# A change to a kernel

A Trainium2 kernel in Tile for eight cores. Each change is traced through the code before it is run; then its result is given, and at the end why.

## The inputs

From the reference program:

~~~python
D_MODEL = 1024
BATCH = 1
SEQ = 1024
DEPTH = 1
CHUNK = 64
Q_BLOCK = 128
EPS = 1e-6
CONV_CH = D_MODEL
CONV_WIDTH = 31
MLA_HEADS = 8
QK_NOPE = 128
QK_ROPE = 64
V_DIM = 128
Q_LORA = D_MODEL // 4
KV_LORA = D_MODEL // 4
ROPE_THETA = 10000.0
PEER_HEADS = 8
PEER_KEYS = 128
PEER_EXPERTS = PEER_KEYS * PEER_KEYS
PEER_QDIM = 256
PEER_TOPK = 16
TOKEN_BLOCK = 128
IN_SIZES = (CONV_CH, CONV_CH, Q_LORA, KV_LORA, QK_ROPE, D_MODEL, D_MODEL)
IN_COLS = sum(IN_SIZES)
IN_SPLITS = [int(i) for i in np.cumsum(IN_SIZES)[:-1]]
kernel_name = "hybrid_conformer_mla_peer_block"
_drawn_inputs = setup_float32
def setup_float32(seed: int = 0) -> dict:
    key = jax.random.key(0)
    ks = jax.random.split(key, 24)
    def nrm(k, shape, scale):
        return jax.random.normal(k, shape, dtype=jnp.float32) * scale
    def gain(k, shape):
        return 1.0 + nrm(k, shape, 0.02)
    L = DEPTH
    return {
        "x": nrm(ks[0], (BATCH, SEQ, D_MODEL), 1.0),
        "norm_mix_g": gain(ks[1], (L, D_MODEL)),
        "w_in": nrm(ks[2], (L, D_MODEL, IN_COLS), D_MODEL ** -0.5),
        "b_gate": nrm(ks[3], (L, 2, D_MODEL), 0.02),
        "conv_dw": nrm(ks[4], (L, CONV_WIDTH, CONV_CH), CONV_WIDTH ** -0.5),
        "conv_dw_b": nrm(ks[5], (L, CONV_CH), 0.02),
        "conv_ln_g": gain(ks[6], (L, CONV_CH)),
        "conv_ln_b": nrm(ks[7], (L, CONV_CH), 0.02),
        "conv_w_pw": nrm(ks[8], (L, CONV_CH, D_MODEL), CONV_CH ** -0.5),
        "q_norm_g": gain(ks[9], (L, Q_LORA)),
        "w_q_up": nrm(ks[10], (L, Q_LORA, MLA_HEADS * (QK_NOPE + QK_ROPE)), Q_LORA ** -0.5),
        "kv_norm_g": gain(ks[11], (L, KV_LORA)),
        "w_kv_up": nrm(ks[12], (L, KV_LORA, MLA_HEADS * (QK_NOPE + V_DIM)), KV_LORA ** -0.5),
        "mla_w_o": nrm(ks[13], (L, MLA_HEADS * V_DIM, D_MODEL), (MLA_HEADS * V_DIM) ** -0.5),
        "w_out": nrm(ks[14], (L, D_MODEL, D_MODEL), D_MODEL ** -0.5),
        "norm_ffn_g": gain(ks[15], (L, D_MODEL)),
        "peer_w_q": nrm(ks[16], (L, D_MODEL, PEER_HEADS * PEER_QDIM), D_MODEL ** -0.5),
        "peer_sub_keys": nrm(ks[17], (L, PEER_HEADS, 2, PEER_KEYS, PEER_QDIM // 2), (PEER_QDIM // 2) ** -0.5),
        "peer_u": nrm(ks[18], (L, PEER_EXPERTS, D_MODEL), D_MODEL ** -0.5),
        "peer_v": nrm(ks[19], (L, PEER_EXPERTS, D_MODEL), D_MODEL ** -0.5),
        "norm_final_g": gain(ks[20], (D_MODEL,)),
    }
def setup_float32(seed=0):
    import zlib
    import numpy as np
    out = dict(_drawn_inputs(seed))
    spreads = {}
    factors = {'norm_mix_g': 6.937,
     'b_gate': 8.0,
     'conv_dw_b': 4.627,
     'conv_ln_g': 7.296,
     'conv_ln_b': 8.0,
     'q_norm_g': 8.0,
     'kv_norm_g': 8.0,
     'norm_ffn_g': 8.0,
     'peer_w_q': 3.954,
     'peer_sub_keys': 3.959,
     'peer_u': 4.358,
     'peer_v': 3.944,
     'norm_final_g': 2.951}
    for name, (base, spread) in spreads.items():
        noise = np.random.default_rng([zlib.crc32(name.encode()), seed]).standard_normal(out[name].shape)
        drawn = base * np.exp(spread * noise) if base else spread * noise
        out[name] = __import__('jax').numpy.asarray(drawn.astype(out[name].dtype))
    for name, factor in factors.items():
        out[name] = (out[name] * factor).astype(out[name].dtype)
    return out
def setup_inputs():
    return {k: jnp.asarray(v).astype(jnp.bfloat16) for k, v in setup_float32(0).items()}
~~~

## The kernel

This version passes the check below.

~~~python
import math
from contextlib import ExitStack
import numpy as np
import concourse.bass as bass
from concourse import mybir
from concourse.kernels.custom_comms.mesh import (
    tile_mesh_allgather_device,
    tile_mesh_alltoall_device,
    tile_mesh_einops_device,
)
F32 = mybir.dt.float32
F16 = mybir.dt.float16
BF = mybir.dt.bfloat16
I32 = mybir.dt.int32
U32 = mybir.dt.uint32
AF = mybir.ActivationFunctionType
OP = mybir.AluOpType
GROUPS = [list(range(8))]
EPS = 1e-6
SEQ = 1024
NCAND = 54
NPE = 18
NDV = 5
CAND = [(0, 1, 0, 16), (1, 1, 16, 8), (2, 2, 24, 5), (4, 4, 34, 3), (8, 8, 46, 1)]
def input_shard_spec():
    m = ("core_a", "core_b", "hbm")
    return {
        "x": (None, m, None),
        "conv_dw": (None, None, m),
        "conv_dw_b": (None, m),
        "w_q_up": (None, None, m),
        "w_kv_up": (None, None, m),
        "peer_u": (None, m, None),
        "peer_v": (None, m, None),
    }
def _tables():
    pos = np.arange(SEQ, dtype=np.float32)
    inv = np.float32(10000.0) ** (-np.arange(0, 64, 2, dtype=np.float32) / np.float32(64))
    ang = pos[:, None] * inv[None, :].astype(np.float32)
    c, s = np.cos(ang).astype(np.float32), np.sin(ang).astype(np.float32)
    loc = np.concatenate([c, c, -s, s], axis=1)
    ct = np.concatenate([c.T] * 4, axis=0)
    st = np.concatenate([s.T] * 4, axis=0)
    ident = np.eye(128, dtype=np.float32)
    sel = np.zeros((128, 240), np.float32)
    for r in range(8):
        for p in range(16):
            sel[r * 16 + p, 112 + p] = 1.0
    return loc, np.ascontiguousarray(ct), np.ascontiguousarray(st), ident, sel
def kernel(tc, ins, outs):
    nc = tc.nc
    out = outs[0]
    loc_np, ct_np, st_np, id_np, sel_np = _tables()
    d_loc = nc.inline_tensor(loc_np, name="t_loc")
    d_ct = nc.inline_tensor(ct_np, name="t_ct")
    d_st = nc.inline_tensor(st_np, name="t_st")
    d_id = nc.inline_tensor(id_np, name="t_id")
    d_sel = nc.inline_tensor(sel_np, name="t_sel")
    pid = nc.partition_id()
    V, A, T, G, S = nc.vector, nc.scalar, nc.tensor, nc.gpsimd, nc.sync
    KB = 1024
    def bc(ap, shape):
        return ap.broadcast_to(shape)
    with ExitStack() as es:
        main = es.enter_context(tc.tile_pool(name="main", bufs=1))
        pers = es.enter_context(tc.tile_pool(name="pers", bufs=1))
        ps = es.enter_context(tc.tile_pool(name="ps", bufs=4, space=bass.MemoryType.PSUM))
        psb = es.enter_context(tc.tile_pool(name="psb", bufs=2, space=bass.MemoryType.PSUM))
        def at(off, shape, dt, name):
            return main.tile(shape, dt, name=name, offset=off)
        def mm1(name="mm"):
            return ps.tile([128, 512], F32, name=name, tag="mm")
        def mm1h(name="mmh", dt=F16):
            return ps.tile([128, 1024], dt, name=name, tag="mm")
        def mm2(name="big"):
            return psb.tile([128, 1024], F32, name=name, tag="big")
        early = es.enter_context(ExitStack())
        ep = early.enter_context(tc.tile_pool(name="ep", bufs=1))
        w_in = ins["w_in"][0]
        x = pers.tile([128, 1024], BF, name="x")
        S.dma_start(out=x[:], in_=ins["x"][0])
        gmix = at(84 * KB, [128, 1024], BF, "gmix")
        S.dma_start(out=gmix[:], in_=ins["norm_mix_g"][0:1, :].broadcast_to([128, 1024]))
        idf = pers.tile([128, 128], F32, name="idf")
        S.dma_start(out=idf[:], in_=d_id[:])
        wqkv = at(0, [128, 8, 576], BF, "wqkv")
        S.dma_start(out=wqkv[:], in_=w_in[:, 2048:2624].rearrange("(k p) c -> p k c", p=128))
        loc = at(13 * KB, [128, 128], F32, "loc")
        S.dma_start(out=loc[:], in_=d_loc[bass.ds(pid * 128, 128), :])
        gq = at(14 * KB, [128, 512], BF, "gq")
        S.dma_start(out=gq[:, 0:256], in_=ins["q_norm_g"][0:1, :].broadcast_to([128, 256]))
        S.dma_start(out=gq[:, 256:512], in_=ins["kv_norm_g"][0:1, :].broadcast_to([128, 256]))
        wab = at(9 * KB, [128, 2, 8, 128], BF, "wab")
        for j in range(2):
            S.dma_start(
                out=wab[:, j],
                in_=w_in[:, bass.ds(pid * 128 + j * 1024, 128)].rearrange("(k p) c -> p k c", p=128),
            )
        npow = pers.tile([128, 2], F32, name="npow")
        V.memset(npow[:], -0.5)
        warm = pers.tile([128, 2], F32, name="warm")
        A.activation(out=warm[:], in_=npow[:], func=AF.Exp)
        onesf = pers.tile([128, 128], F32, name="onesf")
        V.memset(onesf[:], 1.0)
        onesm = pers.tile([128, 128], F16, name="onesm")
        V.memset(onesm[:], 1.0 / 1024)
        onesb = pers.tile([128, 2], BF, name="onesb")
        V.memset(onesb[:], 1.0 / 1024)
        u = ep.tile([128, 30 + SEQ], F16, name="u")
        V.memset(u[:, 0:30], 0.0)
        def rstd_of(pool, ss, n, name, w=1, sl=slice(0, 128), eng=None):
            r = pool.tile([128, w], F32, name=name)
            (G if eng is None else eng).tensor_scalar(out=r[sl], in0=ss, scalar1=1.0 / n, scalar2=EPS, op0=OP.mult, op1=OP.add)
            r2 = pool.tile([128, w], F32, name=name + "p")
            G.tensor_tensor(out=r2[sl], in0=r[sl], in1=npow[sl, 0:w], op=OP.pow)
            return r2
        wz = at(96 * KB, [128, 512], F16, "wz")
        V.memset(wz[:], 0.0)
        wps = mm1("wps")
        for _ in range(11):
            T.matmul(wps[:], wz[:, 0:128], wz[:], start=True, stop=True)
        wide = ep.tile([128, 1024], F32, name="wide")
        ss = ep.tile([128, 1], F32, name="ss")
        A.activation(out=wide[:], in_=x[:], func=AF.Square, accum_out=ss[:])
        xg = at(80 * KB, [128, 1024], F32, "xg")
        V.tensor_tensor(out=xg[:], in0=x[:], in1=gmix[:], op=OP.mult)
        rs = rstd_of(ep, ss[:], 1024, "rs0")
        idh = pers.tile([128, 128], F16, name="idh")
        idb = pers.tile([128, 128], BF, name="idb")
        V.tensor_copy(out=idh[:], in_=idf[:])
        V.tensor_copy(out=idb[:], in_=idf[:])
        n = ep.tile([128, 1024], F32, name="n", tag="wide2")
        for b in range(2):
            V.tensor_scalar(
                out=n[:, b * 512 : b * 512 + 512], in0=xg[:, b * 512 : b * 512 + 512], scalar1=rs[:, 0:1], scalar2=None, op0=OP.mult
            )
        nhi = ep.tile([128, 8, 128], F16, name="nhi")
        nlo = ep.tile([128, 8, 128], F16, name="nlo", tag="nlo")
        for b in range(2):
            np_ = mm1("nps")
            for k in range(4):
                kk = b * 4 + k
                T.transpose(np_[:, k * 128 : (k + 1) * 128], n[:, kk * 128 : (kk + 1) * 128], idf[:])
            hv = nhi[:, b * 4 : b * 4 + 4, :].rearrange("p k t -> p (k t)")
            A.copy(out=hv, in_=np_[:])
            V.tensor_tensor(out=nlo[:, b * 4 : b * 4 + 4, :].rearrange("p k t -> p (k t)"), in0=np_[:], in1=hv, op=OP.subtract)
        ct = at(20 * KB, [128, 1024], F32, "ct")
        st = at(24 * KB, [128, 1024], F32, "st")
        nT = at(96 * KB, [128, 8, 1024], F16, "nT")
        tile_mesh_allgather_device(
            tc, nT[:], nhi[:].rearrange("p k t -> p (k t)"), "R p f -> S p R f", replica_groups=GROUPS, stream="a"
        )
        zqa, zqb = mm1("zqa"), mm1("zqb")
        for zp, c0, c1 in ((zqa, 0, 256), (zqb, 256, 576)):
            for h, nn in enumerate((nhi, nlo)):
                for k in range(8):
                    T.matmul(zp[:, 0 : c1 - c0], nn[:, k, :], wqkv[:, k, c0:c1], start=(k == 0 and h == 0), stop=(k == 7 and h == 1))
        atm = ep.tile([128, 640], F32, name="atm", tag="wide2")
        agq = at(16 * KB, [128, 512], F16, "agq")
        agk = at(17 * KB, [128, 640], F16, "agk")
        aq = at(112 * KB, [128, 8, 4, 128], F16, "aq")
        ak = at(120 * KB, [128, 8, 5, 128], F16, "ak")
        ss2 = ep.tile([128, 2], F32, name="ss2")
        A.activation(out=wide[:, 0:256], in_=zqa[:, 0:256], func=AF.Square, accum_out=ss2[:, 0:1])
        rsq = rstd_of(ep, ss2[:, 0:1], 256, "rsq")
        V.scalar_tensor_tensor(out=atm[:, 0:256], in0=zqa[:, 0:256], scalar=rsq[:, 0:1], in1=gq[:, 0:256], op0=OP.mult, op1=OP.mult)
        A.activation(out=wide[:, 256:512], in_=zqb[:, 0:256], func=AF.Square, accum_out=ss2[:, 1:2])
        rsk = rstd_of(ep, ss2[:, 1:2], 256, "rsk")
        ra = at(15 * KB, [128, 64], F32, "ra")
        rb = at(15 * KB + 512, [128, 64], F32, "rb")
        V.tensor_tensor(out=ra[:], in0=zqb[:, 256:320], in1=loc[:, 0:64], op=OP.mult)
        V.tensor_tensor(out=rb[:, 0:32], in0=zqb[:, 288:320], in1=loc[:, 64:96], op=OP.mult)
        V.tensor_tensor(out=rb[:, 32:64], in0=zqb[:, 256:288], in1=loc[:, 96:128], op=OP.mult)
        V.tensor_tensor(
            out=atm[:, 512:640].rearrange("p (b f) -> p b f", b=2), in0=bc(ra[:].unsqueeze(1), [128, 2, 64]),
            in1=bc(rb[:].unsqueeze(1), [128, 2, 64]), op=OP.add,
        )
        V.scalar_tensor_tensor(out=atm[:, 256:512], in0=zqb[:, 0:256], scalar=rsk[:, 0:1], in1=gq[:, 256:512], op0=OP.mult, op1=OP.mult)
        aps = mm1("aps")
        for k in range(2):
            T.transpose(aps[:, k * 128 : (k + 1) * 128], atm[:, k * 128 : (k + 1) * 128], idf[:])
        A.copy(out=agq[:, 0:256], in_=aps[:, 0:256])
        V.tensor_tensor(out=agq[:, 256:512], in0=aps[:, 0:256], in1=agq[:, 0:256], op=OP.subtract)
        tile_mesh_allgather_device(
            tc, aq[:].rearrange("p r a t -> p r (a t)"), agq[:], "R p f -> S p R f", replica_groups=GROUPS, stream="b"
        )
        aps2 = mm1("aps2")
        for k in (2, 3, 4):
            T.transpose(aps2[:, (k - 2) * 128 : (k - 1) * 128], atm[:, k * 128 : (k + 1) * 128], idf[:])
        A.copy(out=agk[:, 0:256], in_=aps2[:, 0:256])
        V.tensor_tensor(out=agk[:, 256:512], in0=aps2[:, 0:256], in1=agk[:, 0:256], op=OP.subtract)
        A.copy(out=agk[:, 512:640], in_=aps2[:, 256:384])
        V.tensor_tensor(out=agk[64:128, 512:640], in0=aps2[64:128, 256:384], in1=agk[64:128, 512:640], op=OP.subtract)
        tile_mesh_allgather_device(
            tc, ak[:].rearrange("p r a t -> p r (a t)"), agk[:], "R p f -> S p R f", replica_groups=GROUPS, stream="c"
        )
        rows = ep.tile([128, 128], BF, name="rows")
        V.memset(rows[:], 0.0)
        V.tensor_copy(out=rows[0:64, 0:1], in_=agk[0:64, 639:640])
        wq = ep.tile([128, 2, 192], BF, name="wq")
        wkv = ep.tile([128, 2, 256], BF, name="wkv")
        for t_ in (wq[0:1, 0, 0:1], wkv[0:1, 0, 0:1], ct[0:1, 0:1], st[0:1, 0:1]):
            V.tensor_copy(out=t_, in_=agk[64:65, 639:640])
        S.dma_start(out=wq[:], in_=ins["w_q_up"][0].rearrange("(k p) c -> p k c", p=128))
        S.dma_start(out=wkv[:], in_=ins["w_kv_up"][0].rearrange("(k p) c -> p k c", p=128))
        S.dma_start(out=rows[0:31, :], in_=ins["conv_dw"][0])
        S.dma_start(out=rows[31:32, :], in_=ins["conv_dw_b"][:, :])
        S.dma_start(out=rows[32:40, :], in_=ins["conv_ln_g"][0].rearrange("(k c) -> k c", k=8))
        S.dma_start(out=rows[40:48, :], in_=ins["conv_ln_b"][0].rearrange("(k c) -> k c", k=8))
        S.dma_start(out=rows[48:64, :], in_=ins["b_gate"][0].rearrange("a (k c) -> (a k) c", c=128))
        S.dma_start(out=ct[:], in_=d_ct[:])
        S.dma_start(out=st[:], in_=d_st[:])
        wq2 = ep.tile([128, 2, 2, 128], BF, name="wq2")
        V.tensor_copy(out=wq2[:, :, 0, 0:64], in_=wq[:, :, 128:192])
        V.tensor_copy(out=wq2[:, :, 0, 64:128], in_=wq[:, :, 128:192])
        for o in (0, 64):
            V.tensor_scalar(out=wq2[:, :, 1, o : o + 32], in0=wq[:, :, 160:192], scalar1=-1.0, scalar2=None, op0=OP.mult)
            V.tensor_copy(out=wq2[:, :, 1, o + 32 : o + 64], in_=wq[:, :, 128:160])
        ksb = ep.tile([128, 16, 128], BF, name="ksb")
        uraw = [at((64 + 8 * b) * KB, [128, 4, 1024], BF, f"uraw{b}") for b in range(4)]
        wg = at(32 * KB, [128, 8, 2048], BF, "wg")
        gffn = pers.tile([128, 1024], BF, name="gffn")
        gfin = pers.tile([128, 1024], BF, name="gfin")
        for t_ in [ksb[0:1, 0, 0:1], wg[0:1, 0, 0:1], gffn[0:1, 0:1], gfin[0:1, 0:1]] + [t[0:1, 0, 0:1] for t in uraw]:
            V.tensor_copy(out=t_, in_=ak[0:1, 0, 0, 0:1])
        S.dma_start(out=wg[:], in_=w_in[:, 2624:4672].rearrange("(k p) c -> p k c", p=128))
        for b in range(4):
            S.dma_start(out=uraw[b][:], in_=ins["peer_u"][0, b * 512 : (b + 1) * 512, :].rearrange("(i p) d -> p i d", p=128))
        S.dma_start(out=ksb[:], in_=ins["peer_sub_keys"][0].rearrange("h c k d -> k (h c) d"))
        for hf in range(2):
            pa, pb = mm1("pa"), mm1("pb")
            for j, p_ in ((1, pb), (0, pa)):
                for k in range(8):
                    T.matmul(p_[:], wab[:, j, k, :], nT[:, hf * 4 : hf * 4 + 4, k * 128 : (k + 1) * 128], start=(k == 0), stop=(k == 7))
            tb = ep.tile([128, 512], F32, name="tb", tag="wide")
            A.activation(out=tb[:], in_=pb[:], func=AF.Tanh, scale=0.5)
            V.scalar_tensor_tensor(
                out=u[:, 30 + hf * 512 : 30 + (hf + 1) * 512], in0=tb[:], scalar=1.0, in1=pa[:], op0=OP.add, op1=OP.mult
            )
        tp = mm1h("tp", BF)
        T.transpose(tp[:, 0:128], rows[:], idb[:])
        dwT = ep.tile([128, 31], F32, name="dwT")
        V.tensor_scalar(out=dwT[:], in0=tp[:, 0:31], scalar1=0.5, scalar2=None, op0=OP.mult)
        vec = ep.tile([128, 17], F32, name="vec")
        V.tensor_copy(out=vec[:], in_=tp[:, 31:48])
        dwb, lnT = vec[:, 0:1], vec[:, 1:17]
        diag = at(96 * KB, [128, NPE, 128], BF, "diag")
        for j in range(NPE):
            if j % 3 == 2:
                A.activation(out=diag[:, j, :], in_=idb[:], func=AF.Copy, scale=dwT[:, j : j + 1])
            else:
                V.tensor_scalar(out=diag[:, j, :], in0=idb[:], scalar1=dwT[:, j : j + 1], scalar2=None, op0=OP.mult)
        accp = at(101 * KB, [128, 1024], F32, "accp")
        accd = at(105 * KB, [128, 1024], F32, "accd")
        def side_taps():
            nd = NPE + NDV
            for j in range(nd, 31):
                if j == nd:
                    G.tensor_scalar(out=accp[:], in0=u[:, j : j + 1024], scalar1=dwT[:, j : j + 1], scalar2=dwb, op0=OP.mult, op1=OP.add)
                else:
                    pr = at((109 if j % 2 else 130) * KB, [128, 1024], F16, f"pr{j % 2}")
                    A.activation(out=pr[:], in_=u[:, j : j + 1024], func=AF.Copy, scale=dwT[:, j : j + 1])
                    G.tensor_tensor(out=accp[:], in0=accp[:], in1=pr[:], op=OP.add)
                yield
                i = NPE + j - nd
                if i < nd:
                    src = u[:, i : i + 1024]
                    if i == NPE:
                        V.tensor_scalar(out=accd[:], in0=src, scalar1=dwT[:, i : i + 1], scalar2=None, op0=OP.mult)
                    else:
                        V.scalar_tensor_tensor(out=accd[:], in0=src, scalar=dwT[:, i : i + 1], in1=accd[:], op0=OP.mult, op1=OP.add)
                    yield
            G.tensor_tensor(out=accp[:], in0=accp[:], in1=accd[:], op=OP.add)
        def two_pass(dst, lhs_of, src_of):
            first = True
            for k in range(2):
                for lo in range(2):
                    T.matmul(dst, lhs_of(k), src_of(k, lo), start=first, stop=(k == 1 and lo == 1))
                    first = False
        qk = at(132 * KB, [128, 2, 2, 1024], F16, "qk")
        qr = ep.tile([128, 2, 1024], F16, name="qr")
        v = ep.tile([128, 8, 128], F16, name="v")
        qa = ep.tile([128, 1024], F32, name="qa", tag="wide")
        qb = ep.tile([128, 1024], F32, name="qb", tag="wide2")
        for j, (dst, tab) in enumerate(((qa, ct), (qb, st))):
            p_ = mm2("qrp")
            for hf in range(2):
                two_pass(
                    p_[:, hf * 512 : (hf + 1) * 512], lambda k: wq2[:, k, j, :],
                    lambda k, lo: aq[:, hf * 4 : hf * 4 + 4, k + 2 * lo, :],
                )
            V.tensor_tensor(out=dst[:], in0=p_[:], in1=tab[:], op=OP.mult)
        for which, (w, src) in enumerate(((wq, aq), (wkv, ak))):
            p_ = mm2("qkp")
            for hf in range(2):
                two_pass(
                    p_[:, hf * 512 : (hf + 1) * 512], lambda k: w[:, k, 0:128],
                    lambda k, lo: src[:, hf * 4 : hf * 4 + 4, k + 2 * lo, :],
                )
            A.copy(out=qk[:, which, 0, :], in_=p_[:])
            V.tensor_tensor(out=qk[:, which, 1, :], in0=p_[:], in1=qk[:, which, 0, :], op=OP.subtract)
            if which == 0:
                V.tensor_tensor(out=qa[:], in0=qa[:], in1=qb[:], op=OP.add)
                A.copy(out=qr[:, 0, :], in_=qa[:])
                V.tensor_tensor(out=qr[:, 1, :], in0=qa[:], in1=qr[:, 0, :], op=OP.subtract)
        for b in range(2):
            vp = mm1("vp")
            for r in range(4):
                for k in range(2):
                    T.matmul(vp[:, r * 128 : (r + 1) * 128], ak[:, b * 4 + r, k, :], wkv[:, k, 128:256], start=(k == 0), stop=(k == 1))
            A.copy(out=v[:, b * 4 : b * 4 + 4, :].rearrange("p r t -> p (r t)"), in_=vp[:])
        wpw = at(32 * KB, [128, 8, 1024], BF, "wpw")
        wo = at(48 * KB, [128, 8, 1024], BF, "wo")
        wout = at(96 * KB, [128, 8, 1024], BF, "wout")
        wpq = at(64 * KB, [128, 8, 2048], BF, "wpq")
        ys = ep.tile([128, 8, 128], F16, name="ys")
        yr = ep.tile([128, 8, 128], F16, name="yr")
        thg = ep.tile([128, 16, 128], F16, name="thg")
        UT = [at(i * 2 * KB, [128, 8, 128], BF, f"UT{i}") for i in range(16)]
        def f_conv():
            cps = [mm1("cp"), mm1("cp")]
            for j in range(NPE):
                for hf in range(2):
                    T.matmul(cps[hf][:], diag[:, j, :], u[:, hf * 512 + j : hf * 512 + j + 512], start=(j == 0), stop=(j == NPE - 1))
                    if j == NPE - 1:
                        V.tensor_tensor(
                            out=ys[:, hf * 4 : hf * 4 + 4, :].rearrange("p r t -> p (r t)"), in0=cps[hf][:],
                            in1=accp[:, hf * 512 : hf * 512 + 512], op=OP.add,
                        )
                    yield
            tile_mesh_alltoall_device(tc, yr[:], ys[:], replica_groups=GROUPS, stream="b")
        keyT = pers.tile([128, 16, 128], BF, name="keyT")
        def f_keys():
            for b in range(2):
                kp = mm1h("kp", BF)
                for j in range(8):
                    T.transpose(kp[:, j * 128 : (j + 1) * 128], ksb[:, b * 8 + j, :], idb[:])
                A.copy(out=keyT[:, b * 8 : b * 8 + 8, :].rearrange("p a t -> p (a t)"), in_=kp[:])
                yield
        def f_gates():
            for m4 in range(4):
                gp = mm1("gp")
                for j in range(4):
                    m = m4 * 4 + j
                    o = gp[:, j * 128 : (j + 1) * 128]
                    T.matmul(o, rows[:], bc(idb[:, 48 + m : 49 + m], [128, 128]), start=True, stop=False)
                    for k in range(8):
                        T.matmul(o, wg[:, k, m * 128 : (m + 1) * 128], nhi[:, k, :], start=False, stop=(k == 7))
                        if k == 3:
                            yield
                    if j == 3:
                        A.activation(
                            out=thg[:, m4 * 4 : m4 * 4 + 4, :].rearrange("p a t -> p (a t)"), in_=gp[:], func=AF.Tanh, scale=0.5
                        )
                    yield
        def f_ut():
            for i in range(16):
                ur = uraw[i // 4][:, i % 4, :]
                up = mm1h("up", BF)
                for k in range(8):
                    T.transpose(up[:, k * 128 : (k + 1) * 128], ur[:, k * 128 : (k + 1) * 128], idb[:])
                    if k == 3:
                        yield
                (A.copy if i % 4 == 3 else V.tensor_copy)(out=UT[i][:].rearrange("p k e -> p (k e)"), in_=up[:])
                yield
        ysl = ep.tile([128, 8, 128], F16, name="ysl", tag="nlo")
        def f_ln():
            mup = mm1("mup")
            for k in range(8):
                T.matmul(mup[:, 0:128], onesm[:], yr[:, k, :], start=(k == 0), stop=(k == 7))
            yc = ep.tile([128, 8, 128], F32, name="yc", tag="wide")
            V.tensor_tensor(out=yc[:], in0=yr[:], in1=bc(mup[:, 0:128].unsqueeze(1), [128, 8, 128]), op=OP.subtract)
            ysq = ep.tile([128, 8, 128], BF, name="ysq", tag="ys")
            A.activation(out=ysq[:], in_=yc[:], func=AF.Square)
            for t_ in (wo, wout):
                V.tensor_copy(out=t_[0:1, 0, 0:1], in_=yr[0:1, 0, 0:1])
            S.dma_start(out=wo[:], in_=ins["mla_w_o"][0].rearrange("(k p) c -> p k c", p=128))
            S.dma_start(out=wout[:], in_=ins["w_out"][0].rearrange("(k p) c -> p k c", p=128))
            yield
            vap = mm1("vap")
            for k in range(8):
                T.matmul(vap[:, 0:1], ysq[:, k, :], onesb[:, 0:1], start=(k == 0), stop=(k == 7))
            vr = rstd_of(ep, vap[:, 0:1], 1.0, "vr", eng=V)
            dr = ep.tile([128, 128], F32, name="dr")
            V.tensor_scalar(out=dr[:], in0=idf[:], scalar1=vr[:, 0:1], scalar2=None, op0=OP.mult)
            yield
            vbp = mm1("vbp")
            T.matmul(vbp[:, 0:128], onesf[:], dr[:], start=True, stop=True)
            V.tensor_tensor(out=yc[:], in0=yc[:], in1=bc(vbp[:, 0:128].unsqueeze(1), [128, 8, 128]), op=OP.mult)
            for k in range(8):
                V.tensor_scalar(
                    out=yc[:, k, :], in0=yc[:, k, :], scalar1=lnT[:, k : k + 1], scalar2=lnT[:, 8 + k : 9 + k], op0=OP.mult, op1=OP.add
                )
            yt = ep.tile([128, 8, 128], F32, name="yt", tag="wide2")
            A.activation(out=yt[:], in_=yc[:], func=AF.Tanh, scale=0.5)
            V.scalar_tensor_tensor(out=ysl[:], in0=yt[:], scalar=1.0, in1=yc[:], op0=OP.add, op1=OP.mult)
            yield
        def f_all():
            conv, ut, gates, ln, side = f_conv(), f_ut(), f_gates(), f_ln(), side_taps()
            next(side)
            for _ in range(2 * NPE):
                if _ == 2 * NPE - 6:
                    for _z in side:
                        pass
                if _ % 2 == 0:
                    next(side, None)
                next(conv)
                yield
                if _ >= 12:
                    next(gates)
                    yield
            for _ in conv:
                pass
            cnt = 0
            for _ in gates:
                yield
                next(ut)
                yield
            S.dma_start(out=wpw[:], in_=ins["conv_w_pw"][0].rearrange("(k p) c -> p k c", p=128))
            for _ in ut:
                yield
                cnt += 1
                if cnt in (1, 8, 11):
                    next(ln)
            for _ in f_keys():
                yield
        gens = [f_all()]
        def fill(cnt):
            while cnt > 0 and gens:
                try:
                    next(gens[0])
                    cnt -= 1
                except StopIteration:
                    gens.pop(0)
        osend = ep.tile([128, 8, 128], F16, name="osend")
        scale = 1.0 / math.sqrt(192.0)
        stt = {}
        def scores(i):
            L = (i + 1) * 128
            sp = mm2("sp")
            qs = slice(i * 128, (i + 1) * 128)
            for c0 in range(0, L, 512):
                c1 = min(L, c0 + 512)
                nr = (c1 - c0) // 128
                r0 = c0 // 128
                o = sp[:, c0:c1]
                T.matmul(o, qk[:, 0, 0, qs], qk[:, 1, 0, c0:c1], start=True, stop=False)
                T.matmul(o, qk[:, 0, 0, qs], qk[:, 1, 1, c0:c1], start=False, stop=False)
                T.matmul(o, qk[:, 0, 1, qs], qk[:, 1, 0, c0:c1], start=False, stop=False)
                T.matmul(o, qr[:, 0, qs], ak[:, r0 : r0 + nr, 4, :], start=False, stop=False)
                T.matmul(o, qr[:, 1, qs], ak[:, r0 : r0 + nr, 4, :], start=False, stop=True)
            V.memset(sp[0:64, L - 64 : L], -1e30)
            mx = ep.tile([128, 1], F32, name="mx", bufs=2)
            V.reduce_max(out=mx[:], in_=sp[:, 0:L], axis=mybir.AxisListType.X)
            nm = ep.tile([128, 1], F32, name="nm", bufs=2)
            V.tensor_scalar(out=nm[:], in0=mx[:], scalar1=-scale, scalar2=None, op0=OP.mult)
            pe = ep.tile([128, 1024], F16, name="pe", bufs=2)
            sm = ep.tile([128, 1], F32, name="sm", bufs=2)
            A.activation(out=pe[:, 0:L], in_=sp[:, 0:L], func=AF.Exp, bias=nm[:, 0:1], scale=scale, accum_out=sm[:])
            rc = ep.tile([128, 1], F32, name="rc", bufs=2)
            V.reciprocal(out=rc[:], in_=sm[:])
            V.tensor_scalar(out=pe[:, 0:L], in0=pe[:, 0:L], scalar1=rc[:, 0:1], scalar2=None, op0=OP.mult)
            stt[i] = pe
        def transposes(i):
            L = (i + 1) * 128
            pe = stt[i]
            tpp = mm1h("tpp")
            for b in range(i + 1):
                T.transpose(tpp[:, b * 128 : (b + 1) * 128], pe[:, b * 128 : (b + 1) * 128], idh[:])
            pT = ep.tile([128, 1024], F16, name="pT", bufs=2)
            V.tensor_copy(out=pT[:, 0:L], in_=tpp[:, 0:L])
            stt[i] = pT
        def pv(i):
            pT = stt[i]
            ot = mm1("ot")
            for b in range(i + 1):
                T.matmul(ot[:, 0:128], v[:, b, :], pT[:, b * 128 : (b + 1) * 128], start=(b == 0), stop=(b == i))
            A.copy(out=osend[:, i, :], in_=ot[:, 0:128])
        fill(8)
        scores(7)
        fill(8)
        for i in range(7, -1, -1):
            if i > 0:
                scores(i - 1)
            fill(7 if i > 4 else 4)
            transposes(i)
            fill(7 if i > 4 else 4)
            pv(i)
        orv = ep.tile([128, 8, 128], F16, name="orv")
        tile_mesh_alltoall_device(tc, orv[:], osend[:], replica_groups=GROUPS, stream="a")
        V.tensor_copy(out=wpq[0:1, 0, 0:1], in_=orv[0:1, 0, 0:1])
        S.dma_start(out=wpq[:], in_=ins["peer_w_q"][0].rearrange("(k p) c -> p k c", p=128))
        S.dma_start(out=gffn[:], in_=ins["norm_ffn_g"][0:1, :].broadcast_to([128, 1024]))
        mg = ep.tile([128, 8, 128], F16, name="mg", tag="yr")
        t0_ = ep.tile([128, 1024], F32, name="br0", tag="wide")
        t1_ = ep.tile([128, 1024], F32, name="br1", tag="wide2")
        for t_, j, w, src in ((t0_, 0, wpw, ysl), (t1_, 1, wo, orv)):
            for b in range(2):
                p_ = mm1("br")
                for mq in range(4):
                    m = b * 4 + mq
                    for k in range(8):
                        T.matmul(p_[:, mq * 128 : (mq + 1) * 128], w[:, k, m * 128 : (m + 1) * 128], src[:, k, :], start=(k == 0), stop=(k == 7))
                cs = slice(b * 512, b * 512 + 512)
                V.scalar_tensor_tensor(
                    out=t_[:, cs], in0=thg[:, j * 8 + b * 4 : j * 8 + b * 4 + 4, :].rearrange("p a t -> p (a t)"), scalar=1.0,
                    in1=p_[:], op0=OP.add, op1=OP.mult,
                )
                if j == 1:
                    V.scalar_tensor_tensor(
                        out=mg[:, b * 4 : b * 4 + 4, :].rearrange("p a t -> p (a t)"), in0=t0_[:, cs], scalar=0.5, in1=t1_[:, cs],
                        op0=OP.mult, op1=OP.add,
                    )
        fill(5)
        hps = [mm1("hp"), mm1("hp")]
        for kb in range(2):
            for hf in range(2):
                for k in range(kb * 4, kb * 4 + 4):
                    T.matmul(hps[hf][:], mg[:, k, :], wout[:, k, hf * 512 : (hf + 1) * 512], start=(k == 0), stop=(k == 7))
        h = pers.tile([128, 1024], F32, name="h")
        wide2_ = ep.tile([128, 1024], F32, name="wide2_", tag="wide")
        hss2 = pers.tile([128, 2], F32, name="hss2")
        hss = pers.tile([128, 1], F32, name="hss")
        hg = ep.tile([128, 1024], F32, name="hg", tag="wide2")
        for b in range(2):
            cs = slice(b * 512, b * 512 + 512)
            V.scalar_tensor_tensor(out=h[:, cs], in0=hps[b][:], scalar=0.5, in1=x[:, cs], op0=OP.mult, op1=OP.add)
            A.activation(out=wide2_[:, cs], in_=h[:, cs], func=AF.Square, accum_out=hss2[:, b : b + 1])
            (V if b else G).tensor_tensor(out=hg[:, cs], in0=h[:, cs], in1=gffn[:, cs], op=OP.mult)
        G.tensor_tensor(out=hss[:], in0=hss2[:, 0:1], in1=hss2[:, 1:2], op=OP.add)
        rs3 = rstd_of(pers, hss[:], 1024, "rs3")
        xn = ep.tile([128, 1024], F16, name="xn", tag="osend")
        V.tensor_scalar(out=xn[:], in0=hg[:], scalar1=rs3[:, 0:1], scalar2=None, op0=OP.mult)
        fill(1000)
        xp = mm1h("xp")
        xnT = pers.tile([128, 8, 128], F16, name="xnT")
        for k in range(8):
            T.transpose(xp[:, k * 128 : (k + 1) * 128], xn[:, k * 128 : (k + 1) * 128], idh[:])
        V.tensor_copy(out=xnT[:].rearrange("p k t -> p (k t)"), in_=xp[:])
        early.close()
        late = es.enter_context(ExitStack())
        lp = late.enter_context(tc.tile_pool(name="lp", bufs=1))
        xa = at(112 * KB, [128, 8, 1024], F16, "xa")
        tile_mesh_allgather_device(
            tc, xa[:], xnT[:].rearrange("p k t -> p (k t)"), "R p f -> S p R f", replica_groups=GROUPS, stream="a"
        )
        qT = at(128 * KB, [128, 16, 128], F16, "qT")
        for m4 in range(4):
            p_ = mm1("pq")
            for j in range(4):
                m = m4 * 4 + j
                for k in range(8):
                    T.matmul(p_[:, j * 128 : (j + 1) * 128], wpq[:, k, m * 128 : (m + 1) * 128], xnT[:, k, :], start=(k == 0), stop=(k == 7))
            A.copy(out=qT[:, m4 * 4 : m4 * 4 + 4, :].rearrange("p a t -> p (a t)"), in_=p_[:])
        sc = at(132 * KB, [128, 16, 128], F32, "sc")
        for m4 in range(4):
            p_ = mm1("psc")
            for j in range(4):
                m = m4 * 4 + j
                T.matmul(p_[:, j * 128 : (j + 1) * 128], qT[:, m, :], keyT[:, m, :], start=True, stop=True)
            A.copy(out=sc[:, m4 * 4 : m4 * 4 + 4, :].rearrange("p a t -> p (a t)"), in_=p_[:])
        Vt = at(32 * KB, [128, 16, 1024], BF, "Vt")
        V.tensor_copy(out=Vt[0:1, 0, 0:1], in_=xa[0:1, 0, 0:1])
        S.dma_start(out=Vt[:], in_=ins["peer_v"][0].rearrange("(i p) d -> p i d", p=128))
        S.dma_start(out=gfin[:], in_=ins["norm_final_g"][:].rearrange("(o c) -> o c", o=1).broadcast_to([128, 1024]))
        sel = pers.tile([128, 240], F16, name="sel")
        G.dma_start(out=sel[:], in_=d_sel[:])
        iit = lp.tile([128, 128, 16], F16, name="iit")
        G.iota(out=iit[:], pattern=[[1, 128], [0, 16]], base=0, channel_multiplier=0, allow_small_or_imprecise_dtypes=True)
        Hg = [lp.tile([128, 8, 128], F16, name=f"Hg{i}") for i in range(16)]
        def u_tile(i):
            p_ = mm2("hu")
            for hf in range(2):
                for k in range(8):
                    T.matmul(
                        p_[:, hf * 512 : (hf + 1) * 512], UT[i][:, k, :], xa[:, hf * 4 : hf * 4 + 4, k * 128 : (k + 1) * 128],
                        start=(k == 0), stop=(k == 7),
                    )
            A.activation(out=Hg[i][:].rearrange("p r t -> p (r t)"), in_=p_[:], func=AF.Gelu_apprx_tanh)
        u_tile(0)
        tv = lp.tile([128, 16, 16], F32, name="tv")
        ti = lp.tile([128, 16, 16], U32, name="ti")
        for j in range(16):
            V.max(out=tv[:, j, 0:8], in_=sc[:, j, :])
            V.max_index(out=ti[:, j, 0:8], in_max=tv[:, j, 0:8], in_values=sc[:, j, :])
            s2 = lp.tile([128, 128], F32, name="s2", bufs=2)
            V.match_replace(out=s2[:], in_to_replace=tv[:, j, 0:8], in_values=sc[:, j, :], imm_value=-3.0e38)
            V.max(out=tv[:, j, 8:16], in_=s2[:])
            V.max_index(out=ti[:, j, 8:16], in_max=tv[:, j, 8:16], in_values=s2[:])
        tf = lp.tile([128, 16, 16], F32, name="tf")
        V.tensor_copy(out=tf[:], in_=ti[:])
        tvr = tv[:].rearrange("p (h c) k -> p h c k", c=2)
        tfr = tf[:].rearrange("p (h c) k -> p h c k", c=2)
        t1 = lp.tile([128, 8, 16], F32, name="t1")
        V.tensor_scalar(out=t1[:], in0=tfr[:, :, 0, :], scalar1=128.0, scalar2=None, op0=OP.mult)
        cand = at(88 * KB + 0, [128, 8, NCAND], F32, "cand")
        code = at(88 * KB + 1792, [128, 8, NCAND], F32, "code")
        for (r0, nr, c0, w) in CAND:
            sh = [128, 8, nr, w]
            def view(t):
                return t[:, :, c0 : c0 + nr * w].rearrange("p h (a b) -> p h a b", a=nr)
            V.tensor_tensor(
                out=view(cand), in0=bc(tvr[:, :, 0, r0 : r0 + nr].unsqueeze(3), sh), in1=bc(tvr[:, :, 1, 0:w].unsqueeze(2), sh), op=OP.add
            )
            V.tensor_tensor(
                out=view(code), in0=bc(t1[:, :, r0 : r0 + nr].unsqueeze(3), sh), in1=bc(tfr[:, :, 1, 0:w].unsqueeze(2), sh), op=OP.add
            )
        qn = lp.tile([128, NCAND], F32, name="qn")
        G.iota(out=qn[:], pattern=[[-1, NCAND]], base=NCAND, channel_multiplier=0, allow_small_or_imprecise_dtypes=True)
        qn8 = bc(qn[:].unsqueeze(1), [128, 8, NCAND])
        V.scalar_tensor_tensor(out=code[:], in0=qn8, scalar=16384.0, in1=code[:], op0=OP.mult, op1=OP.add)
        th = lp.tile([128, 8, 16], F32, name="th")
        def top16(dst, src, nm):
            for hh in range(8):
                V.max(out=dst[:, hh, 0:8], in_=src[:, hh, :])
                c2 = lp.tile([128, NCAND], F32, name="c2", bufs=2)
                V.match_replace(out=c2[:], in_to_replace=dst[:, hh, 0:8], in_values=src[:, hh, :], imm_value=-3.0e38)
                V.max(out=dst[:, hh, 8:16], in_=c2[:])
        top16(th, cand, "a")
        csh = [128, 8, NCAND]
        msk = at(88 * KB + 3584, [128, 8, NCAND], F32, "msk")
        V.tensor_tensor(out=msk[:], in0=cand[:], in1=bc(th[:, :, 15:16], csh), op=OP.is_ge)
        ex = at(88 * KB + 5376, [128, 8, NCAND], F32, "ex")
        V.tensor_tensor(out=ex[:], in0=cand[:], in1=bc(th[:, :, 0:1], csh), op=OP.subtract)
        for i in range(1, 5):
            u_tile(i)
        A.activation(out=ex[:], in_=ex[:], func=AF.Exp)
        V.tensor_tensor(out=code[:], in0=code[:], in1=msk[:], op=OP.mult)
        V.tensor_tensor(out=ex[:], in0=ex[:], in1=qn8, op=OP.add)
        V.tensor_tensor(out=ex[:], in0=ex[:], in1=msk[:], op=OP.mult)
        c16 = lp.tile([128, 8, 16], F32, name="c16")
        e16 = lp.tile([128, 8, 16], F32, name="e16")
        top16(c16, code, "b")
        top16(e16, ex, "c")
        ci = lp.tile([128, 8, 16], I32, name="ci")
        V.tensor_copy(out=ci[:], in_=c16[:])
        cj = lp.tile([128, 3, 8, 16], I32, name="cj")
        V.tensor_scalar(out=cj[:, 0], in0=ci[:], scalar1=7, scalar2=127, op0=OP.logical_shift_right, op1=OP.bitwise_and)
        V.tensor_scalar(out=cj[:, 1], in0=ci[:], scalar1=127, scalar2=None, op0=OP.bitwise_and)
        V.tensor_scalar(out=cj[:, 2], in0=ci[:], scalar1=14, scalar2=None, op0=OP.logical_shift_right)
        cf = lp.tile([128, 3, 8, 16], F32, name="cf")
        V.tensor_copy(out=cf[:], in_=cj[:])
        V.tensor_tensor(out=e16[:], in0=e16[:], in1=cf[:, 2], op=OP.subtract)
        zs = lp.tile([128, 8], F32, name="zs")
        V.reduce_sum(out=zs[:], in_=e16[:], axis=mybir.AxisListType.X)
        V.reciprocal(out=zs[:], in_=zs[:])
        V.tensor_tensor(out=cf[:, 2], in0=e16[:], in1=bc(zs[:].unsqueeze(2), [128, 8, 16]), op=OP.mult)
        for i in range(5, 8):
            u_tile(i)
        cp_ = mm1("cpT")
        for j in range(3):
            T.transpose(cp_[:, j * 128 : (j + 1) * 128], cf[:, j].rearrange("p h k -> p (h k)"), idf[:])
        cT = lp.tile([128, 3, 128], F16, name="cT")
        V.tensor_copy(out=cT[:].rearrange("p a t -> p (a t)"), in_=cp_[:, 0:384])
        Gr = [at((64 + 8 * c) * KB, [128, 8, 512], F16, f"Gr{c}") for c in range(4)]
        o2t = at(128 * KB, [128, 128, 16], F16, "o2t")
        o1t = at(132 * KB, [128, 128, 16], F16, "o1t")
        ogt = at(136 * KB, [128, 128, 16], F16, "ogt")
        Gs = [at((96 + 8 * b) * KB, [128, 128, 32], F16, f"Gs{b}") for b in range(2)]
        def g_chunk(g):
            c, s = g // 2, g % 2
            ts = slice(g * 16, g * 16 + 16)
            sh = [128, 128, 16]
            V.tensor_tensor(out=o1t[:], in0=iit[:], in1=bc(cT[:, 0, ts].unsqueeze(1), sh), op=OP.is_equal)
            V.tensor_tensor(out=ogt[:], in0=o1t[:], in1=bc(cT[:, 2, ts].unsqueeze(1), sh), op=OP.mult)
            V.tensor_tensor(out=o2t[:], in0=iit[:], in1=bc(cT[:, 1, ts].unsqueeze(1), sh), op=OP.is_equal)
            for t4 in range(4):
                gp = mm1("gg")
                for tt in range(4):
                    t = t4 * 4 + tt
                    T.matmul(gp[:, tt * 128 : (tt + 1) * 128], o2t[:, :, t], ogt[:, :, t], start=True, stop=True)
                o = s * 16 + t4 * 4
                A.copy(
                    out=Gs[c % 2][:, :, o : o + 4].rearrange("p i t -> p t i"),
                    in_=gp[:].rearrange("p (t i) -> p t i", t=4),
                )
            if s == 1:
                tile_mesh_alltoall_device(
                    tc, Gr[c][:], Gs[c % 2][:].rearrange("p (s i) t -> p s (i t)", s=8), replica_groups=GROUPS, stream="b"
                )
        for i in range(8, 16):
            g_chunk(i - 8)
            u_tile(i)
        Ac = [at(8 * b * KB, [128, 16, 2, 128], F16, f"Ac{b}") for b in range(2)]
        oa = at(96 * KB, [128, 8, 1024], BF, "oa")
        ob = at(28 * KB, [128, 1024], BF, "ob")
        fsq = at(24 * KB, [128, 1024], F32, "fsq")
        pos_ = [at((16 + 2 * b) * KB, [128, 1024], F16, f"po{b}") for b in range(2)]
        rrs = [at((20 + 2 * b) * KB, [128, 1024], F16, f"rr{b}") for b in range(2)]
        out_v = out[0].rearrange("(r p) d -> p r d", p=128)
        fin = {}
        def v_group(m):
            c, mm = m // 2, m % 2
            po = pos_[mm]
            for hf in range(2):
                vp_ = mm1("vo")
                for i in range(16):
                    T.matmul(vp_[:], Ac[c % 2][:, i, mm, :], Vt[:, i, hf * 512 : (hf + 1) * 512], start=(i == 0), stop=(i == 15))
                (V.tensor_copy if hf else A.copy)(out=po[:, hf * 512 : (hf + 1) * 512], in_=vp_[:])
            tile_mesh_einops_device(
                tc, rrs[mm][:], po[:], rearrange="R (S p) f -> S (R p) f", sizes={"S": 8}, replica_groups=GROUPS, stream="a"
            )
        def f_group(m):
            c, mm = m // 2, m % 2
            if mm == 0:
                fin[c] = mm2("fin")
            for hf in range(2):
                T.matmul(
                    fin[c][:, hf * 512 : (hf + 1) * 512], sel[:, 112 - 16 * m : 240 - 16 * m], rrs[mm][:, hf * 512 : (hf + 1) * 512],
                    start=(mm == 0), stop=(mm == 1),
                )
        def finish(c):
            sl = slice(32 * c, 32 * c + 32)
            V.tensor_tensor(out=h[sl], in0=fin[c][sl], in1=h[sl], op=OP.add)
            fss = lp.tile([128, 1], F32, name=f"fss{c}")
            A.activation(out=fsq[sl], in_=h[sl], func=AF.Square, accum_out=fss[sl])
            rs4 = rstd_of(lp, fss[sl], 1024, f"rs4{c}", 1, sl)
            V.scalar_tensor_tensor(out=ob[sl], in0=h[sl], scalar=rs4[sl, 0:1], in1=gfin[sl], op0=OP.mult, op1=OP.mult)
            tile_mesh_allgather_device(tc, oa[sl], ob[sl], "R p f -> S p R f", replica_groups=GROUPS, stream="b")
            S.dma_start(out=out_v[sl], in_=oa[sl])
        for c in range(4):
            for i in range(16):
                V.tensor_tensor(
                    out=Ac[c % 2][:, i].rearrange("p m (r t) -> p r m t", r=8),
                    in0=Hg[i][:, :, c * 32 : c * 32 + 32].rearrange("p r (m t) -> p r m t", m=2),
                    in1=Gr[c][:, :, i * 32 : i * 32 + 32].rearrange("p r (m t) -> p r m t", m=2),
                    op=OP.mult,
                )
            for mm in range(2):
                m = c * 2 + mm
                v_group(m)
                if m > 0:
                    f_group(m - 1)
                    if mm == 0:
                        finish(c - 1)
        f_group(7)
        finish(3)
~~~

## The check

Each version is built for the chip and then run in the instruction-level simulator with its race detector on. The run must end, and the outputs must be finite and agree with the reference within bounds. A version can fail by a data race, a semaphore race, a deadlock, NaN or inf, wrong values, a read of memory that it has not written, or a refusal by the build. The simulator fills memory that was never written with NaN and refuses most reads of bytes that still belong to an earlier tile. Tile gives a tile its slot at its first write; tiles of one tag take their slots in the order in which the code first writes them, while other ready work may be reordered; a deadlock over slots is found when the kernel is built.

## Change 1, to the kernel above

~~~diff
--- before.py
+++ after.py
@@ -122,18 +122,15 @@
         wide = ep.tile([128, 1024], F32, name="wide")
         ss = ep.tile([128, 1], F32, name="ss")
         A.activation(out=wide[:], in_=x[:], func=AF.Square, accum_out=ss[:])
-        xg = at(80 * KB, [128, 1024], F32, "xg")
-        V.tensor_tensor(out=xg[:], in0=x[:], in1=gmix[:], op=OP.mult)
         rs = rstd_of(ep, ss[:], 1024, "rs0")
         idh = pers.tile([128, 128], F16, name="idh")
         idb = pers.tile([128, 128], BF, name="idb")
-        V.tensor_copy(out=idh[:], in_=idf[:])
-        V.tensor_copy(out=idb[:], in_=idf[:])
+        A.copy(out=idh[:], in_=idf[:])
+        A.copy(out=idb[:], in_=idf[:])
         n = ep.tile([128, 1024], F32, name="n", tag="wide2")
         for b in range(2):
-            V.tensor_scalar(
-                out=n[:, b * 512 : b * 512 + 512], in0=xg[:, b * 512 : b * 512 + 512], scalar1=rs[:, 0:1], scalar2=None, op0=OP.mult
-            )
+            cs = slice(b * 512, b * 512 + 512)
+            V.scalar_tensor_tensor(out=n[:, cs], in0=x[:, cs], scalar=rs[:, 0:1], in1=gmix[:, cs], op0=OP.mult, op1=OP.mult)
         nhi = ep.tile([128, 8, 128], F16, name="nhi")
         nlo = ep.tile([128, 8, 128], F16, name="nlo", tag="nlo")
         for b in range(2):
@@ -221,12 +218,11 @@
         wg = at(32 * KB, [128, 8, 2048], BF, "wg")
         gffn = pers.tile([128, 1024], BF, name="gffn")
         gfin = pers.tile([128, 1024], BF, name="gfin")
-        for t_ in [ksb[0:1, 0, 0:1], wg[0:1, 0, 0:1], gffn[0:1, 0:1], gfin[0:1, 0:1]] + [t[0:1, 0, 0:1] for t in uraw]:
+        for t_ in [wg[0:1, 0, 0:1], gffn[0:1, 0:1], gfin[0:1, 0:1]] + [t[0:1, 0, 0:1] for t in uraw]:
             V.tensor_copy(out=t_, in_=ak[0:1, 0, 0, 0:1])
         S.dma_start(out=wg[:], in_=w_in[:, 2624:4672].rearrange("(k p) c -> p k c", p=128))
         for b in range(4):
             S.dma_start(out=uraw[b][:], in_=ins["peer_u"][0, b * 512 : (b + 1) * 512, :].rearrange("(i p) d -> p i d", p=128))
-        S.dma_start(out=ksb[:], in_=ins["peer_sub_keys"][0].rearrange("h c k d -> k (h c) d"))
         for hf in range(2):
             pa, pb = mm1("pa"), mm1("pb")
             for j, p_ in ((1, pb), (0, pa)):
@@ -372,10 +368,11 @@
             V.tensor_tensor(out=yc[:], in0=yr[:], in1=bc(mup[:, 0:128].unsqueeze(1), [128, 8, 128]), op=OP.subtract)
             ysq = ep.tile([128, 8, 128], BF, name="ysq", tag="ys")
             A.activation(out=ysq[:], in_=yc[:], func=AF.Square)
-            for t_ in (wo, wout):
+            for t_ in (wo, wout, ksb):
                 V.tensor_copy(out=t_[0:1, 0, 0:1], in_=yr[0:1, 0, 0:1])
             S.dma_start(out=wo[:], in_=ins["mla_w_o"][0].rearrange("(k p) c -> p k c", p=128))
             S.dma_start(out=wout[:], in_=ins["w_out"][0].rearrange("(k p) c -> p k c", p=128))
+            S.dma_start(out=ksb[:], in_=ins["peer_sub_keys"][0].rearrange("h c k d -> k (h c) d"))
             yield
             vap = mm1("vap")
             for k in range(8):
@@ -407,20 +404,19 @@
                 next(conv)
                 yield
                 if _ >= 12:
-                    next(gates)
-                    yield
+                    for _z in range(2):
+                        if next(gates, 0) is None:
+                            yield
             for _ in conv:
                 pass
+            for _ in gates:
+                pass
+            S.dma_start(out=wpw[:], in_=ins["conv_w_pw"][0].rearrange("(k p) c -> p k c", p=128))
             cnt = 0
-            for _ in gates:
-                yield
-                next(ut)
-                yield
-            S.dma_start(out=wpw[:], in_=ins["conv_w_pw"][0].rearrange("(k p) c -> p k c", p=128))
             for _ in ut:
                 yield
                 cnt += 1
-                if cnt in (1, 8, 11):
+                if cnt in (10, 16, 20):
                     next(ln)
             for _ in f_keys():
                 yield
@@ -488,6 +484,7 @@
             pv(i)
         orv = ep.tile([128, 8, 128], F16, name="orv")
         tile_mesh_alltoall_device(tc, orv[:], osend[:], replica_groups=GROUPS, stream="a")
+        fill(1000)
         V.tensor_copy(out=wpq[0:1, 0, 0:1], in_=orv[0:1, 0, 0:1])
         S.dma_start(out=wpq[:], in_=ins["peer_w_q"][0].rearrange("(k p) c -> p k c", p=128))
         S.dma_start(out=gffn[:], in_=ins["norm_ffn_g"][0:1, :].broadcast_to([128, 1024]))
~~~

### Trace

1. The hunks, in order.
 - Hunk 1: `xg` (80–84 KiB) goes. `idh` and `idb` are filled by `A.copy`. `n` (tag `wide2`) comes from one `V.scalar_tensor_tensor` per half over `x`, `rs` and `gmix` (84–86 KiB).
 - Hunk 2: the guard copy and DMA of `ksb` leave the block that follows `ak`.
 - Hunk 3: they return in `f_ln`, guarded by `yr`, with the DMA behind `wo` and `wout` on the sync queue.
 - Hunk 4: `f_all` takes two gate steps per conv step, drains the gates, issues the `wpw` DMA, then runs all of `ut`, with `ln` at counts 10, 16, 20.
 - Hunk 5: `fill(1000)` goes in after the attention alltoall, before the guard write of `wpq`.

2. Operands of the new `n`. `x[:, cs]` and `gmix[:, cs]` are BF [128,512] in SBUF, `rs[:, 0:1]` is an F32 [128,1] scalar, and the output is F32. The scalar-operand section of the Trainium skill's VectorE page allows a per-partition [P,1] operand, and compute is fp32 inside. All start at partition 0, so the two-quadrant hazard does not arise. `x` and `gmix` are filled by DMAs earlier in the code; `rs` is `r2` from the `G` pow. The halves are 0:512 and 512:1024, which cover `n`. The product is now (x·rs)·g instead of (x·g)·rs, a difference of fp32 rounding. Could it flip PEER selections? The change is about 1e-7 relative, far under the F16 rounding in `nhi` and `xn`; a flip would need a near tie. No systematic error follows.

3. Does any later line use `xg`? Only the removed `tensor_scalar` read it. The name `cs` is rebound later in the branch loops before each use there, and no generator reads it. `gmix` is overlaid by `uraw2` (80–88 KiB); the guard copy into `uraw[2]` comes after `n` in code and depends on `ak`, which descends from `n`. Closed.

4. `A.copy(out=idh[:], in_=idf[:])` and the `idb` copy: ScalarE reads F32 SBUF and writes F16 and BF in SBUF, so the 4-byte PSUM write rule does not apply. Zeros and ones are exact in both. First readers are the `tp` transpose, `diag` and `tpp`, all later. Closed.

5. `f_all` by hand. Gates yield 2 per `j`, 4 `j`, 4 `m4`: 32. Trips 0–11 give 12 yields. At trip 12, `next(gates, 0)` returns None twice, so there are two extra yields. Sixteen such trips, 12–27, use all 32: 12 + 16·3 = 60. At trip 28 the call finishes the generator and returns 0; `0 is None` is false, so there is no yield. Later calls also return 0. Trips 28–35 give 8, so conv ends at yield 68. `for _ in conv` then runs the alltoall into `yr`; `for _ in gates` is empty. `ut` gives 32 (to 100) and keys 2 (to 102). Does the inner `_z` upset the outer `_`? They are different names. Closed.

6. Side taps. `side_taps` yields 8 + 5 = 13, with a final add to `accp`. One step is taken before the loop and one per even trip; trip 30 (`2 * NPE - 6`) drains the rest, before trips 34 and 35 read `accp`. Order holds.

7. Does every `ln` step run before `ysl` is read? The fills are 8 + 8, then 14 each for i = 7, 6, 5, then 8 each for i = 4..0: 98 in all. Counts 10, 16 and 20 act on steps 79, 85 and 89. Each of the three `next(ln)` calls meets one of the three yields, and the third writes `ysl`. Step 79 follows the conv alltoall, issued in step 69. So `yr` is produced before `mup` reads it, and `ysl` before the `br` matmuls. Closed.

8. PSUM tag `mm`, 4 slots. During conv the live tiles are two `cp`, one `gp`, and a `tpp` or `ot`: four at most. `gp` is freed by its tanh at j = 3 before the next `gp` exists. Can a fifth be demanded while the four wait on it? `tpp` ends at its `V.tensor_copy` and `ot` at its `A.copy`, neither of which needs a later `mm` tile, so one slot always comes back. After conv: counts 10, 16 and 20 are even, so `up` is complete when `mup`, `vap` or `vbp` is made, and each is consumed within its step. No slot cycle appears.

9. Accumulation bits. Each `gp` region runs its `start=True` matmul through `stop` before the next `j` starts in that bank; the interleaved conv groups sit in other banks. The PSUM page's warning about two open groups in one bank is not met.

10. `ksb`. First write is now `V.tensor_copy(out=t_[0:1, 0, 0:1], in_=yr[0:1, 0, 0:1])`; the [128,16,128] shape takes that index, and F16 to BF is an ordinary cast on one partition. The DMA then overwrites the whole tile, tracked as a write after a write. The only readers are `f_keys`, at steps 101 and 102, after step 79 in code, so Tile inserts the wait. Its tag is its own, so no other tile's slot order shifts. `keyT` is read only after `early.close()`. Is a queue cycle possible? The sync queue carries `wpw`, `wo`, `wout`, `ksb`. `wpw` and `wo` need `wg` (32–64 KiB) freed by the gates; `wout` (96–112 KiB) needs `diag`, `accp`, `accd` and the 109 KiB `pr1` freed by the conv matmuls, the `G` adds and the `ys` adds; `ksb` needs `yr`. All of these precede in code, and none waits on keys. Closed, save that the collective helpers' bodies are not printed; their call order (conv alltoall `b`, then attention alltoall `a`) is unchanged.

11. `wpw` before `wg` is finished? `for _ in gates: pass` precedes the DMA, so every `wg` matmul is already in the code and the overlap orders the write behind it.

12. Shared tags in `ep`. `wide`: `qa`, then `yc` at step 79, then `t0_`. `wide2`: `qb`, `yt`, `t1_`. `ysq` follows `ys` after the alltoall sends it, and `mg` follows `yr`, whose last reader is now also the `ksb` guard. The first-write order is unchanged and each earlier reader comes first.

13. `fill(1000)`. After 98 steps, `ut` stands at its 30th yield: i = 15 has still to transpose `uraw[3]` (88–96 KiB), and the two key blocks remain. The new line runs these before `V.tensor_copy(out=wpq[0:1, 0, 0:1], ...)` claims 64–96 KiB. Every `uraw` reader therefore precedes the overlaying tile in code. The later `fill(5)` and `fill(1000)` find `gens` empty and return. `osend` is untouched by the drained steps.

14. Weighing. No allocation grows and `xg` is gone. The riskiest new access is the late `ksb` load, read by keys in the drain: its guard on `yr` and DMA at step 79 come before steps 101–102, and nothing it waits for depends on keys. The next is the doubled gate rate, which keeps `mm` at four live tiles. A near-tie flip from the reordered product is only remote. The forecast is that the version passes.

Verdict before the run: it passes the check (chance of passing: 91 in 100).

### Result

The version passed the check.

## Why change 1 passed

A near version deadlocked:

~~~text
concourse.bass_interp.DeadlockException: Deadlock detected!
Tile br0_1090 (needed by I-1125, InstTensorScalarPtr from kernel.py::505) is waiting for a slot of tag 'wide' of pool 'ep' (bufs=1); all of that tag's slots are held by yc_1046.
Tile wpq_472 (needed by I-1086, InstTensorCopy from kernel.py::491) is waiting for a slot of tag 'offset=65536 bytes=32768 bufs=1 align_bytes=32' of pool 'main' (bufs=1); live tiles on the bytes of that tag's free slots: uraw2_313, uraw3_314.
If the tiles on a line above must be live at the same time, raise bufs= for their tag or give some of them another tag.
[cut]
~~~

From that version to this one:

~~~diff
--- before.py
+++ after.py
@@ -113,5 +113,5 @@
             (G if eng is None else eng).tensor_scalar(out=r[sl], in0=ss, scalar1=1.0 / n, scalar2=EPS, op0=OP.mult, op1=OP.add)
             r2 = pool.tile([128, w], F32, name=name + "p")
-            (G if eng is None else eng).tensor_tensor(out=r2[sl], in0=r[sl], in1=npow[sl, 0:w], op=OP.pow)
+            G.tensor_tensor(out=r2[sl], in0=r[sl], in1=npow[sl, 0:w], op=OP.pow)
             return r2
         wz = at(96 * KB, [128, 512], F16, "wz")
@@ -123,7 +123,5 @@
         ss = ep.tile([128, 1], F32, name="ss")
         A.activation(out=wide[:], in_=x[:], func=AF.Square, accum_out=ss[:])
-        xg = at(80 * KB, [128, 1024], F32, "xg")
-        V.tensor_tensor(out=xg[:], in0=x[:], in1=gmix[:], op=OP.mult)
-        rs = rstd_of(ep, ss[:], 1024, "rs0", eng=V)
+        rs = rstd_of(ep, ss[:], 1024, "rs0")
         idh = pers.tile([128, 128], F16, name="idh")
         idb = pers.tile([128, 128], BF, name="idb")
@@ -132,7 +130,6 @@
         n = ep.tile([128, 1024], F32, name="n", tag="wide2")
         for b in range(2):
-            V.tensor_scalar(
-                out=n[:, b * 512 : b * 512 + 512], in0=xg[:, b * 512 : b * 512 + 512], scalar1=rs[:, 0:1], scalar2=None, op0=OP.mult
-            )
+            cs = slice(b * 512, b * 512 + 512)
+            V.scalar_tensor_tensor(out=n[:, cs], in0=x[:, cs], scalar=rs[:, 0:1], in1=gmix[:, cs], op0=OP.mult, op1=OP.mult)
         nhi = ep.tile([128, 8, 128], F16, name="nhi")
         nlo = ep.tile([128, 8, 128], F16, name="nlo", tag="nlo")
@@ -408,8 +405,7 @@
                 yield
                 if _ >= 12:
-                    next(gates, None)
-                    yield
-                    next(gates, None)
-                    yield
+                    for _z in range(2):
+                        if next(gates, 0) is None:
+                            yield
             for _ in conv:
                 pass
@@ -489,4 +485,5 @@
         orv = ep.tile([128, 8, 128], F16, name="orv")
         tile_mesh_alltoall_device(tc, orv[:], osend[:], replica_groups=GROUPS, stream="a")
+        fill(1000)
         V.tensor_copy(out=wpq[0:1, 0, 0:1], in_=orv[0:1, 0, 0:1])
         S.dma_start(out=wpq[:], in_=ins["peer_w_q"][0].rearrange("(k p) c -> p k c", p=128))
~~~

The case is decided by how many generator steps run before the branch loop. The three `next(ln)` calls must be emitted before `t0_`, which shares tag `wide` (bufs=1) with `yc`.

`if next(gates, 0) is None:` yields only for real gate steps, so conv costs 36 + 32 = 68. The fills total 98, and `ln` runs in steps 79, 85 and 89. `fill(1000)` empties the rest before `wpq` is claimed.

The near version yielded twice on every trip from 12 to 35, also after `gates` had ended: 36 + 48 = 84. The 98 fills then emitted only 14 of the 32 `ut` steps and one of the three `ln` steps, since count 16 was not reached. `yc` was still to be read by code emitted after `br0`. The message says the same: `br0_1090` waits for `wide`, held by `yc_1046`, while `wpq_472` waits for `uraw2_313` and `uraw3_314`. Likely `yt` also waited for `wide2`, held by `t1_` until `t0_` exists; the message is cut.

The kernel before the change also left two `ut` steps at 98 and passed, because its `ln` steps fell at 78, 85 and 88. So late `ut` work alone is not the fault. Either the conditional `yield` or the added `fill(1000)` alone would likely suffice against this deadlock (not run). The rule is the stated slot order plus the message.

On a chip. No chip run of this version is shown, and a pass in the simulator leaves that open.

The trace in hindsight. The forecast was right. Steps 5 and 7 decided it, and step 13 added the drain; their 68, 98, 79, 85, 89 and 102 recount correctly.

Step 6 is false in "trip 30 (`2 * NPE - 6`) drains the rest". There are 13 side yields: one is taken before the loop and twelve on even trips 0 to 22, so trip 24 ends the generator with the final add and trip 30 finds nothing. The order claimed there still holds.

Step 10 rested partly on unprinted collective helpers. The pass settles the doubt about the `mm` slots, and those about the late `ksb` load and the rounding of `n` for the simulator only.

To carry over. When a change re-paces generator work drawn by a fixed number of fill steps, count the yields, including those made after an inner generator has ended, and check that the last reader of each single-slot tile is emitted before that tag's next tile.
